# A change to a kernel

A Trainium2 kernel in Tile. Each change is traced through the code before it is run; then its result is given, and at the end why.

## The inputs

From the reference program:

~~~python
D_MODEL = 1024
BATCH = 1
SEQ = 512
DEPTH = 2
D_PLE = 256
HEAD_DIM = 64
N_HEADS_SGU = 4
N_HEADS_RET = 6
N_HEADS_FOX = 6
W_SGU = N_HEADS_SGU * HEAD_DIM
W_RET = N_HEADS_RET * HEAD_DIM
W_FOX = N_HEADS_FOX * HEAD_DIM
D_MIX = W_SGU + W_RET + W_FOX
CHUNK = 128
D_FF = 4 * D_MODEL
CONV_WIDTH = 3
ROPE_BASE = 10000.0
RMS_EPS = 1e-6
IN_SPLIT_SIZES = (W_SGU, W_SGU, W_RET, W_RET, W_RET, W_RET, W_FOX, W_FOX, W_FOX, N_HEADS_FOX)
N_IN = sum(IN_SPLIT_SIZES)
IN_SPLIT_POINTS = tuple(int(v) for v in np.cumsum(IN_SPLIT_SIZES)[:-1])
kernel_name = "hymba_style_sgu_retention_fox_block"
_drawn_inputs = setup_inputs
def setup_inputs(seed: int = 0) -> dict:
    key = jax.random.key(seed)
    ks = jax.random.split(key, 24)
    f32 = jnp.float32
    def nrm(k, shape, scale):
        return jax.random.normal(k, shape, f32) * scale
    def gain(k, shape):
        return 1.0 + 0.05 * jax.random.normal(k, shape, f32)
    return {
        "x": nrm(ks[0], (BATCH, SEQ, D_MODEL), 1.0),
        "p": nrm(ks[1], (DEPTH, BATCH, SEQ, D_PLE), 1.0),
        "positions": jnp.broadcast_to(jnp.arange(SEQ, dtype=jnp.int32)[None, :], (BATCH, SEQ)),
        "mix_pre_g": gain(ks[2], (DEPTH, D_MODEL)),
        "w_in": nrm(ks[3], (DEPTH, D_MODEL, N_IN), D_MODEL ** -0.5),
        "sgu_v_g": gain(ks[4], (DEPTH, N_HEADS_SGU, HEAD_DIM)),
        "sgu_w": nrm(ks[5], (DEPTH, N_HEADS_SGU, CHUNK, CHUNK), CHUNK ** -0.5),
        "sgu_b": 1.0 + 0.01 * jax.random.normal(ks[6], (DEPTH, N_HEADS_SGU, CHUNK), f32),
        "fox_b_f": 3.0 + 0.5 * jax.random.normal(ks[7], (DEPTH, N_HEADS_FOX), f32),
        "w_o": nrm(ks[8], (DEPTH, D_MIX, D_MODEL), D_MIX ** -0.5),
        "mix_post_g": gain(ks[9], (DEPTH, D_MODEL)),
        "ffn_pre_g": gain(ks[10], (DEPTH, D_MODEL)),
        "w_gate": nrm(ks[11], (DEPTH, D_MODEL, D_FF), D_MODEL ** -0.5),
        "w_up": nrm(ks[12], (DEPTH, D_MODEL, D_FF), D_MODEL ** -0.5),
        "conv_w": nrm(ks[13], (DEPTH, CONV_WIDTH, D_FF), CONV_WIDTH ** -0.5),
        "conv_b": nrm(ks[14], (DEPTH, D_FF), 0.01),
        "w_down": nrm(ks[15], (DEPTH, D_FF, D_MODEL), D_FF ** -0.5),
        "ffn_post_g": gain(ks[16], (DEPTH, D_MODEL)),
        "ple_pre_g": gain(ks[17], (DEPTH, D_MODEL)),
        "w_ple_gate": nrm(ks[18], (DEPTH, D_MODEL, D_MODEL), D_MODEL ** -0.5),
        "w_ple_proj": nrm(ks[19], (DEPTH, D_PLE, D_MODEL), D_PLE ** -0.5),
        "ple_post_g": gain(ks[20], (DEPTH, D_MODEL)),
    }
def setup_inputs(seed=0):
    import zlib
    import numpy as np
    out = dict(_drawn_inputs(seed))
    spreads = {}
    factors = {'sgu_v_g': 94.059, 'sgu_b': 200.0, 'conv_b': 8.0, 'ple_pre_g': 4.199, 'fox_b_f': 26.28}
    for name, (base, spread) in spreads.items():
        noise = np.random.default_rng([zlib.crc32(name.encode()), seed]).standard_normal(out[name].shape)
        drawn = base * np.exp(spread * noise) if base else spread * noise
        out[name] = __import__('jax').numpy.asarray(drawn.astype(out[name].dtype))
    for name, factor in factors.items():
        out[name] = (out[name] * factor).astype(out[name].dtype)
    return out
~~~

## The kernel

This version passes the check below.

~~~python
from contextlib import ExitStack
import numpy as np
import concourse.bass as bass
import concourse.tile as tile
from concourse import mybir
F32 = mybir.dt.float32
F32R = mybir.dt.float32r
BF16 = mybir.dt.bfloat16
I32 = mybir.dt.int32
AF = mybir.ActivationFunctionType
ALU = mybir.AluOpType
AX = mybir.AxisListType
P = 128
D = 1024
S = 512
NCH = 4
DEPTH = 2
KB = 8
DFF = 4096
NIN = 3206
EPS = 1e-6
C_U, C_V, C_RQ, C_RK, C_RV, C_RG, C_FQ, C_FK, C_FV, C_FF = 0, 256, 512, 896, 1280, 1664, 2048, 2432, 2816, 3200
MAGIC = 0x5F3759DF - (1 << 22) - (1 << 31)
ROUND = 12582912.0
def two_pi_parts():
    import math
    from decimal import Decimal
    left = Decimal("6.28318530717958647692528676655900576839433879875021")
    parts = []
    for k in range(4):
        m, e = math.frexp(float(left))
        q = math.floor(m * 64) / 64 if k < 3 else m
        c = float(np.float32(math.ldexp(q, e)))
        parts.append(c)
        left -= Decimal(c)
    parts.append(float(np.float32(float(left))))
    return parts
def constants():
    idx = np.arange(P, dtype=np.float64)
    lg = np.log(1.0 - 2.0 ** (-5.0 - np.arange(6, dtype=np.float64)))
    diff = idx[None, :] - idx[:, None]
    decay = np.where(diff >= 0, np.exp(lg[:, None, None] * np.maximum(diff, 0.0)), 0.0) / 8.0
    qdec = np.exp(lg[:, None] * (idx + 1.0))
    kdec = np.exp(lg[:, None] * (P - 1.0 - idx)) / 8.0
    cd = np.exp(lg * P)
    hf = np.repeat(np.arange(2), 64)
    c = {}
    c["ident"] = np.eye(P)
    c["decay"] = decay.transpose(1, 0, 2).reshape(P, 6 * P)
    c["qdec"] = np.stack([qdec[2 * p + hf] for p in range(3)], 1).reshape(P, 3 * P)
    c["kdec"] = kdec.T
    c["cd"] = np.stack([cd[2 * p + hf] for p in range(3)], 1)
    c["invf"] = (10000.0 ** (-np.arange(32, dtype=np.float64) / 32))[np.arange(P) % 32][:, None]
    c["cum"] = np.concatenate([(idx[:, None] <= idx[None, :]).astype(np.float64), np.ones((P, 384))], 1)
    c["mask"] = np.where(idx[None, :] <= idx[:, None], 0.0, -1e30)
    return {k: np.ascontiguousarray(v.astype(np.float32)) for k, v in c.items()}
def body(ctx, tc, a, out, dbg=None):
    nc = tc.nc
    V, A, G, T = nc.vector, nc.scalar, nc.gpsimd, nc.tensor
    cp = ctx.enter_context(tc.tile_pool(name="cp", bufs=1))
    wp = ctx.enter_context(tc.tile_pool(name="wp", bufs=1))
    pp = ctx.enter_context(tc.tile_pool(name="pp", bufs=8, space=bass.MemoryType.PSUM))
    def bank(name="ps"):
        return pp.tile([P, 512], F32, tag="ps", name=name)
    def wk(name, shape=(P, 512), dt=F32):
        return wp.tile(list(shape), dt, tag="wk", name=name, bufs=11)
    def small(name, n, dt=F32, bufs=4):
        return wp.tile([P, n], dt, tag=f"{name}_{n}", name=name, bufs=bufs)
    def const(name, q=G):
        ap = a["c_" + name]
        t = cp.tile(list(ap.shape), F32, name="k_" + name)
        q.dma_start(out=t, in_=ap)
        return t
    x = cp.tile([P, NCH, D], F32, name="x")
    xv = a["x"][0].rearrange("(c p) d -> p c d", p=P)
    for c in range(NCH):
        nc.sync.dma_start(out=x[:, c, :], in_=xv[:, c, :])
    def gain(name, l):
        t = wp.tile([P, D], F32, tag="gbc", name=f"{name}{l}", bufs=2)
        G.dma_start(out=t, in_=a[name][l:l + 1, :].to_broadcast([P, D]))
        return t
    g_first = gain("mix_pre_g", 0)
    ident = const("ident")
    invf = const("invf")
    posi = wk("posi", dt=I32)
    G.dma_start(out=posi, in_=a["positions"][0:1, :].to_broadcast([P, S]))
    mask = wk("mask", (P, P))
    G.dma_start(out=mask, in_=a["c_mask"])
    decay = const("decay")
    qdec = const("qdec")
    kdec = const("kdec")
    cd = const("cd")
    cum = const("cum")
    ident_b = cp.tile([P, P], BF16, name="ident_b")
    mask_b = cp.tile([P, P], BF16, name="mask_b")
    V.tensor_copy(ident_b, ident)
    V.tensor_copy(mask_b, mask)
    sinT = cp.tile([P, S], F32, name="sinT")
    cosT = cp.tile([P, S], F32, name="cosT")
    def rotary_tables():
        ang = wk("ang")
        n = wk("angn")
        V.tensor_copy(ang, posi)
        V.tensor_scalar(out=ang, in0=ang, scalar1=invf[:, 0:1], scalar2=None, op0=ALU.mult)
        V.tensor_scalar(out=n, in0=ang, scalar1=float(1.0 / (2.0 * np.pi)), scalar2=ROUND, op0=ALU.mult, op1=ALU.add)
        V.tensor_scalar(out=n, in0=n, scalar1=-ROUND, scalar2=None, op0=ALU.add)
        for part in two_pi_parts():
            V.scalar_tensor_tensor(out=ang, in0=n, scalar=-part, in1=ang, op0=ALU.mult, op1=ALU.add)
        V.tensor_scalar(out=ang, in0=ang, scalar1=3.1415925, scalar2=-3.1415925, op0=ALU.min, op1=ALU.max)
        A.activation(sinT, ang, AF.Sin)
        V.scalar_tensor_tensor(out=n, in0=ang, scalar=-1.0, in1=ang, op0=ALU.mult, op1=ALU.max)
        V.tensor_scalar(out=n, in0=n, scalar1=-1.0, scalar2=float(np.pi / 2), op0=ALU.mult, op1=ALU.add)
        A.activation(cosT, n, AF.Sin)
    def rstd(parts, n, width=1, eng=None):
        e = eng or V
        vh = small("vh", width)
        if len(parts) == 2:
            e.tensor_tensor(out=vh, in0=parts[0], in1=parts[1], op=ALU.add)
            src = vh
        else:
            src = parts[0]
        e.tensor_scalar(out=vh, in0=src, scalar1=0.5 / n, scalar2=0.5 * EPS, op0=ALU.mult, op1=ALU.add)
        y = small("y", width)
        yi = y.bitcast(I32)
        e.tensor_scalar(out=yi, in0=vh.bitcast(I32), scalar1=1, scalar2=None, op0=ALU.logical_shift_right)
        e.tensor_scalar(out=yi, in0=yi, scalar1=-1, scalar2=MAGIC, op0=ALU.mult, op1=ALU.add)
        t = small("t", width)
        for _ in range(3):
            if width == 1:
                e.tensor_scalar(out=t, in0=y, scalar1=y[:, 0:1], scalar2=vh[:, 0:1], op0=ALU.mult, op1=ALU.mult)
                e.tensor_scalar(out=y, in0=t, scalar1=1.5, scalar2=y[:, 0:1], op0=ALU.subtract, op1=ALU.mult)
            else:
                e.tensor_tensor(out=t, in0=y, in1=y, op=ALU.mult)
                e.tensor_tensor(out=t, in0=t, in1=vh, op=ALU.mult)
                e.scalar_tensor_tensor(out=y, in0=t, scalar=1.5, in1=y, op0=ALU.subtract, op1=ALU.mult)
        return y
    def junk():
        return wp.tile([P, D], BF16, tag="junk", name="junk", bufs=1)
    def split(dst_hi, dst_lo, src):
        A.copy(dst_hi, src)
        V.tensor_tensor(out=dst_lo, in0=src, in1=dst_hi.bitcast(F32), op=ALU.subtract)
    def new_hT():
        return wp.tile([P, 2, KB, S], F32R, tag="hT", name="hT")
    def norm_chunk(c, g, hT):
        ss = small("ss", 1)
        A.activation(junk(), x[:, c, :], AF.Square, accum_out=ss)
        r = rstd([ss], D)
        for hf in range(2):
            cs = slice(hf * 512, hf * 512 + 512)
            h = wk("h")
            V.scalar_tensor_tensor(out=h, in0=x[:, c, cs], scalar=r[:, 0:1], in1=g[:, cs], op0=ALU.mult, op1=ALU.mult)
            ps = bank("hps")
            for k in range(4):
                T.transpose(ps[:, k * P:(k + 1) * P], h[:, k * P:(k + 1) * P], ident)
            pv = ps.rearrange("p (k t) -> p k t", k=4)
            ks, ts = slice(hf * 4, hf * 4 + 4), slice(c * P, c * P + P)
            split(hT[:, 0, ks, ts], hT[:, 1, ks, ts], pv)
    def post_chunk(c, halves, g):
        ss, fg = [], []
        for hf, src in enumerate(halves):
            s1 = small("s1", 1)
            A.activation(junk()[:, 0:512], src, AF.Square, accum_out=s1)
            f = wk("fg")
            V.tensor_tensor(out=f, in0=src, in1=g[:, hf * 512:hf * 512 + 512], op=ALU.mult)
            ss.append(s1)
            fg.append(f)
        r = rstd(ss, D)
        for hf in range(2):
            cs = slice(hf * 512, hf * 512 + 512)
            V.scalar_tensor_tensor(out=x[:, c, cs], in0=fg[hf], scalar=r[:, 0:1], in1=x[:, c, cs], op0=ALU.mult, op1=ALU.add)
    def raw_tile():
        return wp.tile([P, 1024], F32, tag="raw", name="raw", bufs=3)
    def whl_tile():
        return wp.tile([P, 2, 512], F32R, tag="whl", name="whl", bufs=8)
    def fm_unit(w, col):
        raw = raw_tile()
        nc.sync.dma_start(out=raw.rearrange("p (k n) -> p k n", k=KB), in_=w[:, col:col + P].rearrange("(k p) n -> p k n", p=P))
        ts = []
        for hf in range(2):
            t = whl_tile()
            split(t[:, 0, :], t[:, 1, :], raw[:, hf * 512:hf * 512 + 512])
            ts.append(t)
        return lambda k, i: ts[k // 4][:, i, (k % 4) * P:(k % 4) * P + P]
    def tm_units(w, row, col, n, nk):
        units = []
        for k in range(0, nk, 2):
            raw = raw_tile()
            rv = raw.rearrange("p (k n) -> p k n", k=2)
            r0 = row + k * P
            nc.sync.dma_start(out=rv[:, :, 0:n], in_=w[r0:r0 + 2 * P, col:col + n].rearrange("(k p) n -> p k n", p=P))
            for j in range(2):
                t = whl_tile()
                split(t[:, 0, 0:n], t[:, 1, 0:n], rv[:, j, 0:n])
                units.append(t)
        return units
    def mm3(ps, l_hi, l_lo, r_hi, r_lo, first, last):
        T.matmul(ps, lhsT=l_hi, rhs=r_hi, start=first, stop=False)
        T.matmul(ps, lhsT=l_hi, rhs=r_lo, start=False, stop=False)
        T.matmul(ps, lhsT=l_lo, rhs=r_hi, start=False, stop=last)
    def tm_mm(ps, act, k, c, u, n, first, last):
        ts = slice(c * P, c * P + P)
        mm3(ps[:, 0:n], act[:, 0, k, ts], act[:, 1, k, ts], u[:, 0, 0:n], u[:, 1, 0:n], first, last)
    def fm_mm(ps, act, w, t0, t1):
        for k in range(KB):
            mm3(ps[:, t0:t1], w(k, 0), w(k, 1), act[:, 0, k, t0:t1], act[:, 1, k, t0:t1], k == 0, k == KB - 1)
    def tm_chunk_major(act, units, n, done):
        nk = len(units)
        for c in range(NCH):
            ps = bank()
            for k in range(nk):
                tm_mm(ps, act, k, c, units[k], n, k == 0, k == nk - 1)
            done(c, ps)
    def to_concat(cc, blk, o):
        ps = bank("cps")
        for c in range(NCH):
            T.transpose(ps[:, c * P:(c + 1) * P], o[:, c * P:(c + 1) * P], ident)
        split(cc[:, 0, blk, :], cc[:, 1, blk, :], ps)
    def mixers(l, hT):
        w_in = a["w_in"][l]
        big = wp.tile([P, 4096], F32, tag="big", name="mixb")
        a16 = wp.tile([P, 4096], F32, tag="a16", name="mixa")
        rv = big[:, 0:1536].rearrange("p (c n) -> p c n", c=NCH)
        sg = big[:, 1536:3072].rearrange("p (c n) -> p c n", c=NCH)
        au = big[:, 3072:4096].rearrange("p (c n) -> p c n", c=NCH)
        fv = a16[:, 0:1536].rearrange("p (c n) -> p c n", c=NCH)
        av = a16[:, 1536:2560].rearrange("p (c n) -> p c n", c=NCH)
        cst = a16[0:6, 2560:4096].rearrange("p (r t) -> p r t", r=3)
        cc = wp.tile([P, 2, KB, S], F32R, tag="act", name="cc")
        wn = wk("sguw")
        G.dma_start(out=wn.rearrange("p (h s) -> p h s", h=4), in_=a["sgu_w"][l].rearrange("h t s -> t h s"))
        G.affine_select(out=wn, in_=wn, pattern=[[0, 4], [-1, P]], compare_op=ALU.is_ge, fill=0.0, base=0, channel_multiplier=1)
        ps = bank("wtps")
        for h in range(4):
            T.transpose(ps[:, h * P:(h + 1) * P], wn[:, h * P:(h + 1) * P], ident)
        wT = wp.tile([P, 512], F32, tag="wT", name="wT")
        A.copy(wT, ps)
        sb = wk("sgub", (P, P))
        G.dma_start(out=sb[0:4, :], in_=a["sgu_b"][l])
        ps = bank("sbps")
        T.transpose(ps[:, 0:4], sb[0:4, :], ident[0:4, 0:4])
        bT = small("bT", 4, bufs=2)
        V.tensor_copy(bT, ps[:, 0:4])
        gv = wp.tile([P, 256], F32, tag="gv", name="gv")
        G.dma_start(out=gv, in_=a["sgu_v_g"][l].rearrange("h d -> (h d)").unsqueeze(0).to_broadcast([P, 256]))
        fb = small("fb", 6, bufs=2)
        G.dma_start(out=fb, in_=a["fox_b_f"][l:l + 1, :].to_broadcast([P, 6]))
        def uv_done(c, ps):
            A.activation(au[:, c, :], ps[:, 0:256], AF.Gelu_apprx_tanh)
            A.activation(av[:, c, :], ps[:, 256:512], AF.Gelu_apprx_tanh)
        tm_chunk_major(hT, tm_units(w_in, 0, C_U, 512, KB), 512, uv_done)
        tm_chunk_major(hT, tm_units(w_in, 0, C_RV, 384, KB), 384, lambda c, ps: V.tensor_copy(rv[:, c, :], ps[:, 0:384]))
        ss = small("ss16", 16, bufs=2)
        for hf in range(2):
            sq = wk("sq")
            src = a16[:, 1536 + hf * 512:1536 + hf * 512 + 512]
            A.activation(sq, src, AF.Square)
            V.tensor_reduce(out=ss[:, hf * 8:hf * 8 + 8], in_=sq.rearrange("p (g d) -> p g d", d=64), axis=AX.X, op=ALU.add)
        r16 = rstd([ss], 64, 16)
        for c in range(NCH):
            v3 = av[:, c, :].rearrange("p (h d) -> p h d", h=4)
            V.tensor_tensor(out=v3, in0=v3, in1=r16[:, c * 4:c * 4 + 4].unsqueeze(2).to_broadcast([P, 4, 64]), op=ALU.mult)
            V.tensor_tensor(out=av[:, c, :], in0=av[:, c, :], in1=gv, op=ALU.mult)
        oa = [wk("oa") for _ in range(2)]
        for c2 in range(2):
            ps = bank("sps")
            pv = ps.rearrange("p (c h d) -> p c h d", c=2, h=4)
            for c in range(2):
                for h in range(4):
                    T.matmul(pv[:, c, h, :], lhsT=wT[:, h * P:(h + 1) * P], rhs=av[:, c2 * 2 + c, h * 64:h * 64 + 64], start=True, stop=True)
            for h in range(4):
                ov = oa[h // 2].rearrange("p (c s d) -> p c s d", c=NCH, s=2)
                V.scalar_tensor_tensor(
                    out=ov[:, c2 * 2:c2 * 2 + 2, h % 2, :], in0=pv[:, :, h, :], scalar=bT[:, h:h + 1],
                    in1=au[:, c2 * 2:c2 * 2 + 2, h * 64:h * 64 + 64], op0=ALU.add, op1=ALU.mult)
        for b in range(2):
            to_concat(cc, b, oa[b])
        tm_chunk_major(hT, tm_units(w_in, 0, C_RG, 384, KB), 384, lambda c, ps: A.activation(sg[:, c, :], ps[:, 0:384], AF.Silu))
        lf = small("lf", 24)
        lfv = lf.rearrange("p (c h) -> p c h", c=NCH)
        def fv_done(c, ps):
            A.copy(fv[:, c, :], ps[:, 0:384])
            V.tensor_tensor(out=lfv[:, c, :], in0=ps[:, 384:390], in1=fb, op=ALU.add)
        tm_chunk_major(hT, tm_units(w_in, 0, C_FV, 390, KB), 390, fv_done)
        e, z, z2, q = (small(n, 24) for n in ("e", "z", "z2", "q"))
        V.scalar_tensor_tensor(out=e, in0=lf, scalar=-1.0, in1=lf, op0=ALU.mult, op1=ALU.max)
        A.activation(e, e, AF.Exp, scale=-1.0)
        V.tensor_scalar(out=z, in0=e, scalar1=2.0, scalar2=None, op0=ALU.add)
        V.reciprocal(z, z)
        V.tensor_tensor(out=z, in0=z, in1=e, op=ALU.mult)
        V.tensor_tensor(out=z2, in0=z, in1=z, op=ALU.mult)
        V.tensor_scalar(out=q, in0=z2, scalar1=1.0 / 17, scalar2=None, op0=ALU.mult)
        for d in (15, 13, 11, 9, 7, 5, 3):
            V.scalar_tensor_tensor(out=q, in0=q, scalar=1.0 / d, in1=z2, op0=ALU.add, op1=ALU.mult)
        V.scalar_tensor_tensor(out=q, in0=q, scalar=1.0, in1=z, op0=ALU.add, op1=ALU.mult)
        V.tensor_scalar(out=lf, in0=lf, scalar1=0.0, scalar2=None, op0=ALU.min)
        V.scalar_tensor_tensor(out=lf, in0=q, scalar=-2.0, in1=lf, op0=ALU.mult, op1=ALU.add)
        if dbg:
            dbg(f"lf{l}", lf)
        ps = bank("cumps")
        for c in range(NCH):
            T.matmul(ps[0:6, c * P:512], lhsT=lfv[:, c, :], rhs=cum[:, 0:512 - c * P], start=c == 0, stop=c == NCH - 1)
        A.copy(cst[:, 0, :], ps[0:6, :])
        V.memset(cst[:, 1, :], 1.0)
        A.mul(cst[:, 2, :], ps[0:6, :], -1.0)
        def fox_proj(p):
            tiles = []
            for i, c0 in enumerate((C_FQ, C_FK)):
                w = fm_unit(w_in, c0 + p * P)
                ps = bank("fps")
                fm_mm(ps, hT, w, 0, S)
                for s in range(2):
                    t = wk("fq" if i == 0 else "fk")
                    if i == 0:
                        A.mul(t[0:64, :], ps[s * 64:s * 64 + 64, :], 0.125)
                    else:
                        A.copy(t[0:64, :], ps[s * 64:s * 64 + 64, :])
                    h = 2 * p + s
                    G.dma_start(out=t[64:66, :], in_=cst[h:h + 1, i:i + 2, :])
                    tiles.append(t)
            return tiles
        def fox_attend(p, tiles):
            o = wk("fo")
            ov = o.rearrange("p (c s d) -> p c s d", c=NCH, s=2)
            for s in range(2):
                h = 2 * p + s
                q, k = tiles[s], tiles[2 + s]
                nm, den = small("nm", 4), small("den", 4)
                ops = bank("ops")
                for c in range(NCH):
                    n = (c + 1) * P
                    ps = bank("sps")
                    T.matmul(ps[:, 0:n], lhsT=q[0:66, c * P:n], rhs=k[0:66, 0:n], start=True, stop=False)
                    T.matmul(ps[:, c * P:n], lhsT=ident_b, rhs=mask_b, start=False, stop=True)
                    V.tensor_reduce(out=nm[:, c:c + 1], in_=ps[:, 0:n], axis=AX.X, op=ALU.max, negate=True)
                    e = wk("pe")
                    A.activation(e[:, 0:n], ps[:, 0:n], AF.Exp, bias=nm[:, c:c + 1], accum_out=den[:, c:c + 1])
                    tp = bank("tps")
                    for j in range(c + 1):
                        T.transpose(tp[:, j * P:(j + 1) * P], e[:, j * P:(j + 1) * P], ident)
                    et = wk("pt")
                    (A.copy if c % 2 else V.tensor_copy)(et[:, 0:n], tp[:, 0:n])
                    for j in range(c + 1):
                        T.matmul(ops[:, c * 64:c * 64 + 64], lhsT=et[:, j * P:(j + 1) * P], rhs=fv[:, j, h * 64:h * 64 + 64], start=j == 0, stop=j == c)
                V.reciprocal(den, den)
                V.tensor_tensor(out=ov[:, :, s, :], in0=ops[:, 0:256].rearrange("p (c d) -> p c d", c=NCH), in1=den.unsqueeze(2).to_broadcast([P, NCH, 64]), op=ALU.mult)
            to_concat(cc, 5 + p, o)
        def ret_proj(p):
            res = []
            for c0 in (C_RQ, C_RK):
                w = fm_unit(w_in, c0 + p * P)
                ps = bank("rps")
                fm_mm(ps, hT, w, 0, S)
                r, m = wk("rr"), wk("rm")
                for s in (0, 64):
                    A.mul(r[s:s + 32, :], ps[s + 32:s + 64, :], -1.0)
                    A.copy(r[s + 32:s + 64, :], ps[s:s + 32, :])
                V.tensor_tensor(out=m, in0=ps, in1=cosT, op=ALU.mult)
                V.tensor_tensor(out=r, in0=r, in1=sinT, op=ALU.mult)
                V.tensor_tensor(out=m, in0=m, in1=r, op=ALU.add)
                res.append(m)
            return res
        def ret_core(p, q, k):
            inn = []
            for s in range(2):
                fs = slice(s * 64, s * 64 + 64)
                ps = bank("ips")
                for c in range(NCH):
                    T.matmul(ps[:, c * P:(c + 1) * P], lhsT=k[fs, c * P:(c + 1) * P], rhs=q[fs, c * P:(c + 1) * P], start=True, stop=True)
                t = wk("inn")
                h = 2 * p + s
                V.tensor_tensor(out=t.rearrange("p (c t) -> p c t", c=NCH), in0=ps.rearrange("p (c t) -> p c t", c=NCH),
                                in1=decay[:, h * P:(h + 1) * P].unsqueeze(1).to_broadcast([P, NCH, P]), op=ALU.mult)
                inn.append(t)
            ps = bank("kps")
            for c in range(NCH - 1):
                T.transpose(ps[:, c * P:(c + 1) * P], k[:, c * P:(c + 1) * P], ident)
            kt = wk("kt")
            for s in range(2):
                h = 2 * p + s
                kv = kt[:, 0:384].rearrange("p (c s d) -> p c s d", c=3, s=2)[:, :, s, :]
                V.tensor_scalar(out=kv, in0=ps[:, 0:384].rearrange("p (c s d) -> p c s d", c=3, s=2)[:, :, s, :], scalar1=kdec[:, h:h + 1], scalar2=None, op0=ALU.mult)
            qd = wk("qd")
            V.tensor_tensor(out=qd.rearrange("p (c t) -> p c t", c=NCH), in0=q.rearrange("p (c t) -> p c t", c=NCH),
                            in1=qdec[:, p * P:(p + 1) * P].unsqueeze(1).to_broadcast([P, NCH, P]), op=ALU.mult)
            kvp = bank("kvps")
            for c in range(NCH - 1):
                for s in range(2):
                    h = 2 * p + s
                    T.matmul(kvp[s * 64:s * 64 + 64, c * 64:c * 64 + 64], lhsT=kt[:, c * P + s * 64:c * P + s * 64 + 64], rhs=rv[:, c, h * 64:h * 64 + 64], start=True, stop=True)
            R = wk("R")
            V.tensor_copy(R[:, 0:64], kvp[:, 0:64])
            for c in (1, 2):
                V.scalar_tensor_tensor(out=R[:, c * 64:c * 64 + 64], in0=R[:, c * 64 - 64:c * 64], scalar=cd[:, p:p + 1], in1=kvp[:, c * 64:c * 64 + 64], op0=ALU.mult, op1=ALU.add)
            ops = [bank("rops") for _ in range(2)]
            for c in range(NCH):
                for s in range(2):
                    h = 2 * p + s
                    fs = slice(s * 64, s * 64 + 64)
                    dst = ops[s][:, c * 64:c * 64 + 64]
                    T.matmul(dst, lhsT=inn[s][:, c * P:(c + 1) * P], rhs=rv[:, c, h * 64:h * 64 + 64], start=True, stop=c == 0)
                    if c:
                        T.matmul(dst, lhsT=qd[fs, c * P:(c + 1) * P], rhs=R[fs, c * 64 - 64:c * 64], start=False, stop=True)
            sq = wk("rsq")
            for s in range(2):
                A.activation(sq[:, s * 256:s * 256 + 256], ops[s][:, 0:256], AF.Square)
            ss = small("ss8", 8, bufs=2)
            V.tensor_reduce(out=ss, in_=sq.rearrange("p (g d) -> p g d", d=64), axis=AX.X, op=ALU.add)
            r8 = rstd([ss], 64, 8)
            o = wk("ro")
            ov = o.rearrange("p (c s d) -> p c s d", c=NCH, s=2)
            sv = sg[:, :, p * P:(p + 1) * P].rearrange("p c (s d) -> p c s d", s=2)
            for s in range(2):
                V.tensor_tensor(out=ov[:, :, s, :], in0=ops[s][:, 0:256].rearrange("p (c d) -> p c d", c=NCH), in1=r8[:, s * 4:s * 4 + 4].unsqueeze(2).to_broadcast([P, NCH, 64]), op=ALU.mult)
            V.tensor_tensor(out=ov, in0=ov, in1=sv, op=ALU.mult)
            to_concat(cc, 2 + p, o)
        f0 = fox_proj(0)
        r0 = ret_proj(0)
        fox_attend(0, f0)
        f1 = fox_proj(1)
        ret_core(0, *r0)
        fox_attend(1, f1)
        r1 = ret_proj(1)
        f2 = fox_proj(2)
        ret_core(1, *r1)
        fox_attend(2, f2)
        r2 = ret_proj(2)
        ret_core(2, *r2)
        if dbg:
            dbg(f"cc{l}", cc.bitcast(F32))
        return cc
    def out_proj(l, cc, g, nxt):
        w = a["w_o"][l]
        order = (0, 1, 5, 6, 7, 2, 3, 4)
        first = [bank("wo0") for _ in range(NCH)]
        for i, k in enumerate(order):
            raw = raw_tile()
            nc.sync.dma_start(out=raw[:, 0:512], in_=w[k * P:(k + 1) * P, 0:512])
            u = whl_tile()
            split(u[:, 0, :], u[:, 1, :], raw[:, 0:512])
            for c in range(NCH):
                tm_mm(first[c], cc, k, c, u, 512, i == 0, i == KB - 1)
        def done(c, ps):
            post_chunk(c, (first[c], ps), g)
            nxt(c)
        tm_chunk_major(cc, tm_units(w, 0, 512, 512, KB), 512, done)
    def ffn(l, hT, g, nxt):
        cpar = wk("cpar")
        G.dma_start(out=cpar[0:96, 0:P], in_=a["conv_w"][l].rearrange("j (b f) -> (j b) f", f=P))
        G.dma_start(out=cpar[96:128, 0:P], in_=a["conv_b"][l].rearrange("(b f) -> b f", f=P))
        ps = bank("cpps")
        T.transpose(ps[:, 0:P], cpar[:, 0:P], ident)
        cw = wp.tile([P, 4, 32], F32, tag="cw", name="cw")
        V.tensor_copy(cw, ps[:, 0:P].rearrange("p (j b) -> p j b", j=4))
        facc = wp.tile([P, NCH, D], F32, tag="big", name="facc")
        for q in range(4):
            act = wp.tile([P, 2, KB, S], F32R, tag="act", name="act")
            def finish(b, gps, ups):
                B = q * KB + b
                cv = wk("cv")
                A.activation(cv, gps, AF.Identity, bias=cw[:, 3, B:B + 1], scale=cw[:, 2, B:B + 1])
                V.scalar_tensor_tensor(out=cv[:, 1:S], in0=gps[:, 0:S - 1], scalar=cw[:, 1, B:B + 1], in1=cv[:, 1:S], op0=ALU.mult, op1=ALU.add)
                V.scalar_tensor_tensor(out=cv[:, 2:S], in0=gps[:, 0:S - 2], scalar=cw[:, 0, B:B + 1], in1=cv[:, 2:S], op0=ALU.mult, op1=ALU.add)
                A.activation(cv, cv, AF.Gelu_apprx_tanh)
                V.tensor_tensor(out=cv, in0=cv, in1=ups, op=ALU.mult)
                split(act[:, 0, b, :], act[:, 1, b, :], cv)
            b = 0
            if q == 0:
                ws = []
                for b in range(2):
                    ws.append(fm_unit(a["w_gate"][l], b * P))
                    ws.append(fm_unit(a["w_up"][l], b * P))
                pss = [bank("gu") for _ in range(4)]
                for t0 in (0, 256):
                    for w, ps in zip(ws, pss):
                        fm_mm(ps, hT, w, t0, t0 + 256)
                finish(0, pss[0], pss[1])
                finish(1, pss[2], pss[3])
                b = 2
            while b < KB:
                col = (q * KB + b) * P
                w = fm_unit(a["w_gate"][l], col)
                gps = bank("gps")
                fm_mm(gps, hT, w, 0, S)
                w = fm_unit(a["w_up"][l], col)
                ups = bank("ups")
                fm_mm(ups, hT, w, 0, S)
                finish(b, gps, ups)
                b += 1
            wd = a["w_down"][l]
            for hf in range(2):
                cs = slice(hf * 512, hf * 512 + 512)
                if q == 3 and hf == 1:
                    def done(c, ps):
                        V.tensor_tensor(out=facc[:, c, 512:1024], in0=ps, in1=facc[:, c, 512:1024], op=ALU.add)
                        post_chunk(c, (facc[:, c, 0:512], facc[:, c, 512:1024]), g)
                        nxt(c)
                    tm_chunk_major(act, tm_units(wd, q * 1024, 512, 512, KB), 512, done)
                    continue
                units = tm_units(wd, q * 1024, hf * 512, 512, KB)
                banks = [bank("dn") for _ in range(NCH)]
                for k in range(KB):
                    for c in range(NCH):
                        tm_mm(banks[c], act, k, c, units[k], 512, k == 0, k == KB - 1)
                for c in range(NCH):
                    if q == 0:
                        A.copy(facc[:, c, cs], banks[c])
                    else:
                        V.tensor_tensor(out=facc[:, c, cs], in0=banks[c], in1=facc[:, c, cs], op=ALU.add)
    def ple_embed(l):
        pT = [wk("pT", (P, 512), F32R) for _ in range(4)]
        for c2 in range(2):
            pr = wk("pr")
            prv = pr.rearrange("p (c n) -> p c n", c=2)
            G.dma_start(out=prv, in_=a["p"][l, 0, c2 * 256:c2 * 256 + 256, :].rearrange("(c p) n -> p c n", p=P))
            for k in range(2):
                ps = bank("pps")
                for c in range(2):
                    T.transpose(ps[:, c * P:(c + 1) * P], prv[:, c, k * P:(k + 1) * P], ident)
                ts = slice(c2 * 256, c2 * 256 + 256)
                split(pT[2 * k][:, ts], pT[2 * k + 1][:, ts], ps[:, 0:256])
        e = wp.tile([P, NCH, D], F32, tag="a16", name="e")
        for hf in range(2):
            units = tm_units(a["w_ple_proj"][l], 0, hf * 512, 512, 2)
            for c in range(NCH):
                ps = bank("eps")
                ts = slice(c * P, c * P + P)
                for k in range(2):
                    mm3(ps, pT[2 * k][:, ts], pT[2 * k + 1][:, ts], units[k][:, 0, :], units[k][:, 1, :], k == 0, k == 1)
                A.copy(e[:, c, hf * 512:hf * 512 + 512], ps)
        return e
    def ple(l, hT, e, g, nxt):
        w = a["w_ple_gate"][l]
        sums = {}
        for hf in range(2):
            cs = slice(hf * 512, hf * 512 + 512)
            def done(c, ps):
                sgm = wk("sgm")
                A.activation(sgm, ps, AF.Sigmoid)
                V.tensor_tensor(out=e[:, c, cs], in0=e[:, c, cs], in1=sgm, op=ALU.mult)
                if hf:
                    post_chunk(c, (e[:, c, 0:512], e[:, c, 512:1024]), g)
                    nxt(c)
            tm_chunk_major(hT, tm_units(w, 0, hf * 512, 512, KB), 512, done)
    ov = out[0].rearrange("(c p) d -> p c d", p=P)
    hT = new_hT()
    for c in range(NCH):
        norm_chunk(c, g_first, hT)
    rotary_tables()
    for l in range(DEPTH):
        cc = mixers(l, hT)
        g_post, g_pre = gain("mix_post_g", l), gain("ffn_pre_g", l)
        hT = new_hT()
        out_proj(l, cc, g_post, lambda c: norm_chunk(c, g_pre, hT))
        if dbg:
            dbg(f"x1_{l}", x)
        g_post, g_pre2 = gain("ffn_post_g", l), gain("ple_pre_g", l)
        hT2 = None
        holder = {}
        def after_ffn(c):
            if "h" not in holder:
                holder["h"] = new_hT()
            norm_chunk(c, g_pre2, holder["h"])
        ffn(l, hT, g_post, after_ffn)
        if dbg:
            dbg(f"x2_{l}", x)
        e = ple_embed(l)
        g_post = gain("ple_post_g", l)
        if l + 1 < DEPTH:
            g_pre3 = gain("mix_pre_g", l + 1)
            nh = {}
            def after_ple(c):
                if "h" not in nh:
                    nh["h"] = new_hT()
                norm_chunk(c, g_pre3, nh["h"])
            ple(l, holder["h"], e, g_post, after_ple)
            hT = nh["h"]
        else:
            ple(l, holder["h"], e, g_post, lambda c: nc.sync.dma_start(out=ov[:, c, :], in_=x[:, c, :]))
_INS = ["x", "p", "positions", "mix_pre_g", "w_in", "sgu_v_g", "sgu_w", "sgu_b", "fox_b_f", "w_o", "mix_post_g",
        "ffn_pre_g", "w_gate", "w_up", "conv_w", "conv_b", "w_down", "ffn_post_g", "ple_pre_g", "w_ple_gate",
        "w_ple_proj", "ple_post_g"]
def kernel(**inputs):
    import concourse.bacc as _bacc
    from concourse.bass_utils import run_bass_kernel_spmd as _run
    nc = _bacc.Bacc("TRN2", target_bir_lowering=False, num_devices=1)
    arrays, aps = {}, {}
    given = {n: np.ascontiguousarray(inputs[n]) for n in _INS}
    given.update({"c_" + n: v for n, v in constants().items()})
    for n, v in given.items():
        arrays[f"in_{n}_dram"] = v
        aps[n] = nc.dram_tensor(f"in_{n}_dram", v.shape, mybir.dt.from_np(v.dtype), kind="ExternalInput").ap()
    out = nc.dram_tensor("out_0_dram", (1, S, D), F32, kind="ExternalOutput").ap()
    with tile.TileContext(nc) as tc:
        with ExitStack() as ctx:
            body(ctx, tc, aps, out)
    r = _run(nc, [arrays], core_ids=[0])
    return r.results[0]["out_0_dram"]
~~~

## The check

Each version is built for the chip and then run in the instruction-level simulator with its race detector on. The run must end, and the outputs must be finite and agree with the reference within bounds. A version can fail by a data race, a semaphore race, a deadlock, NaN or inf, wrong values, a read of memory that it has not written, or a refusal by the build. The simulator fills memory that was never written with NaN and refuses most reads of bytes that still belong to an earlier tile. Tile gives a tile its slot at its first write; tiles of one tag take their slots in the order in which the code first writes them, while other ready work may be reordered; a deadlock over slots is found when the kernel is built.

## Change 1, to the kernel above

~~~diff
--- before.py
+++ after.py
@@ -22,6 +22,212 @@
 C_U, C_V, C_RQ, C_RK, C_RV, C_RG, C_FQ, C_FK, C_FV, C_FF = 0, 256, 512, 896, 1280, 1664, 2048, 2432, 2816, 3200
 MAGIC = 0x5F3759DF - (1 << 22) - (1 << 31)
 ROUND = 12582912.0
+class Plan:
+    HOP = 90
+    RATE = {"PE": 2.4, "ACT": 1.4, "DVE": 0.96, "POOL": 0.5}
+    FIXED = {"PE": 4, "ACT": 160, "DVE": 68, "POOL": 100, "SP": 60}
+    def __init__(self):
+        self.ops = []
+        self.tiles = {}
+        self.offset = 0
+    def pool(self, pool):
+        plan = self
+        def tile_(shape, dt, tag, name, bufs):
+            t = pool.tile(shape, dt, tag=tag, name=name, bufs=bufs)
+            plan.tiles[t.tensor.name] = [tag, bufs, [], 0]
+            return t
+        return tile_
+    def engine(self, name, eng):
+        plan = self
+        class Engine:
+            def __getattr__(self, method):
+                def record(*args, **kw):
+                    plan.record(name, getattr(eng, method), method, args, kw)
+                return record
+        return Engine()
+    @staticmethod
+    def region(ap):
+        dims = [tuple(d) for d in ap.ap]
+        step, parts = dims[0]
+        p0, f0 = divmod(ap.offset, step) if step else (0, ap.offset)
+        runs = [(f0, f0 + 1)]
+        for st, n in reversed(dims[1:]):
+            if st == 0 or n == 1:
+                continue
+            lo, hi = runs[0]
+            if len(runs) == 1 and st <= hi - lo:
+                runs = [(lo, hi + st * (n - 1))]
+            else:
+                runs = [(a + i * st, b + i * st) for i in range(n) for a, b in runs]
+        return p0, p0 + parts, runs
+    @staticmethod
+    def overlap(a, b):
+        if a[0] >= b[1] or b[0] >= a[1]:
+            return False
+        return any(x0 < y1 and y0 < x1 for x0, x1 in a[2] for y0, y1 in b[2])
+    def record(self, engine, fn, method, args, kw):
+        i = len(self.ops)
+        outs, ins = [], []
+        first = True
+        for k, v in [(None, v) for v in args] + list(kw.items()):
+            if not isinstance(v, bass.AP):
+                continue
+            is_out = k in ("out", "accum_out") or (k is None and first)
+            if k is None:
+                first = False
+            (outs if is_out else ins).append(v)
+        deps, news, used = set(), [], []
+        for aps, write in ((ins, False), (outs, True)):
+            for ap in aps:
+                name = ap.tensor.name
+                if name not in self.tiles:
+                    continue
+                t = self.tiles[name]
+                used.append(name)
+                if not t[2]:
+                    news.append(name)
+                r = self.region(ap)
+                for j, w, q in t[2]:
+                    if (write or w) and j != i and j not in deps and self.overlap(r, q):
+                        deps.add(j)
+                t[2].append((i, write, r))
+        self.ops.append((engine, fn, args, kw, deps, news, used, self.cost(engine, method, outs, ins, kw), i + self.offset))
+    def cost(self, engine, method, outs, ins, kw):
+        if "dma" in method:
+            n = 4.0
+            for d in outs[0].shape:
+                n *= d
+            return self.FIXED["SP"], n
+        n = 1
+        for d in outs[0].shape[1:]:
+            n *= d
+        if method in ("tensor_reduce",):
+            n = 1
+            for d in ins[0].shape[1:]:
+                n *= d
+        c = self.FIXED[engine]
+        if engine == "PE":
+            if method == "transpose":
+                return 108, 0
+            dt = kw["lhsT"].dtype
+            if dt == F32R:
+                return max(n, 256) / 2.4 + 2, 0
+            return n * (4 if dt == F32 else 1) / 2.4 + 4, 0
+        rate = self.RATE[engine]
+        if method == "reciprocal":
+            rate /= 8
+        if engine == "DVE" and method in ("tensor_copy",) and bass.MemoryType.PSUM not in str(ins[0].space):
+            rate *= 2
+        return c + n / rate, 0
+    def issue(self):
+        import heapq
+        ops = self.ops
+        n = len(ops)
+        left = [0] * n
+        users = [[] for _ in range(n)]
+        for i, o in enumerate(ops):
+            left[i] = len(o[4])
+            for j in o[4]:
+                users[j].append(i)
+        uses = {}
+        for o in ops:
+            for t in set(o[6]):
+                uses[t] = uses.get(t, 0) + 1
+        fifo, slots = {}, {}
+        for o in ops:
+            for t in o[5]:
+                tag, bufs = self.tiles[t][0], self.tiles[t][1]
+                fifo.setdefault(tag, []).append(t)
+                slots.setdefault(tag, [0] * bufs)
+        head = {tag: 0 for tag in fifo}
+        ready_at = [0.0] * n
+        names = ("PE", "ACT", "DVE", "POOL", "SP")
+        free = {e: 0.0 for e in names}
+        waiting = {e: [] for e in names}
+        ready = {e: [] for e in names}
+        done_at = [0.0] * n
+        dma_free = 0.0
+        order = []
+        parked = {}
+        finish = []
+        def offer(i, now):
+            o = ops[i]
+            at = ready_at[i]
+            for t in o[5]:
+                tag = self.tiles[t][0]
+                if fifo[tag][head[tag]] != t:
+                    parked.setdefault(tag, []).append(i)
+                    return
+                if not slots[tag]:
+                    parked.setdefault(tag, []).append(i)
+                    return
+            for t in o[5]:
+                tag = self.tiles[t][0]
+                at = max(at, heapq.heappop(slots[tag]))
+                head[tag] += 1
+            heapq.heappush(waiting[o[0]], (max(at, now), o[8], i))
+            for t in o[5]:
+                unpark(self.tiles[t][0], now)
+        def unpark(tag, now):
+            for k in sorted(parked.pop(tag, [])):
+                offer(k, now)
+        def complete(i, now):
+            for t in set(ops[i][6]):
+                uses[t] -= 1
+                if not uses[t]:
+                    tag = self.tiles[t][0]
+                    heapq.heappush(slots[tag], now)
+                    unpark(tag, now)
+            for j in users[i]:
+                if ops[i][0] != "PE" or ops[j][0] != "PE":
+                    release(j, now)
+        def release(j, now):
+            left[j] -= 1
+            ready_at[j] = max(ready_at[j], now)
+            if not left[j]:
+                offer(j, now)
+        for i in range(n):
+            if not left[i]:
+                offer(i, 0.0)
+        now = 0.0
+        while len(order) < n:
+            progress = False
+            for e in names:
+                while waiting[e] and waiting[e][0][0] <= now:
+                    _, pr, i = heapq.heappop(waiting[e])
+                    heapq.heappush(ready[e], (pr, i))
+                if ready[e] and free[e] <= now:
+                    _, i = heapq.heappop(ready[e])
+                    busy, nbytes = ops[i][7]
+                    free[e] = now + busy
+                    end = now + busy + self.HOP
+                    if nbytes:
+                        dma_free = max(dma_free, now + 700) + nbytes / 330.0
+                        end = dma_free + 1400
+                    order.append(i)
+                    heapq.heappush(finish, (end, i))
+                    if e == "PE":
+                        for j in users[i]:
+                            if ops[j][0] == "PE":
+                                release(j, now + busy)
+                    progress = True
+            if progress:
+                continue
+            nxt = [finish[0][0]] if finish else []
+            for e in names:
+                if ready[e]:
+                    nxt.append(free[e])
+                elif waiting[e]:
+                    nxt.append(max(free[e], waiting[e][0][0]))
+            t = min(x for x in nxt)
+            now = max(now, t)
+            while finish and finish[0][0] <= now:
+                _, i = heapq.heappop(finish)
+                complete(i, now)
+        self.span = now
+        for i in order:
+            o = ops[i]
+            o[1](*o[2], **o[3])
 def two_pi_parts():
     import math
     from decimal import Decimal
@@ -56,27 +262,30 @@
     return {k: np.ascontiguousarray(v.astype(np.float32)) for k, v in c.items()}
 def body(ctx, tc, a, out, dbg=None):
     nc = tc.nc
-    V, A, G, T = nc.vector, nc.scalar, nc.gpsimd, nc.tensor
+    plan = Plan()
+    V, A, G, T, SY = (plan.engine(n, e) for n, e in (
+        ("DVE", nc.vector), ("ACT", nc.scalar), ("POOL", nc.gpsimd), ("PE", nc.tensor), ("SP", nc.sync)))
     cp = ctx.enter_context(tc.tile_pool(name="cp", bufs=1))
     wp = ctx.enter_context(tc.tile_pool(name="wp", bufs=1))
     pp = ctx.enter_context(tc.tile_pool(name="pp", bufs=8, space=bass.MemoryType.PSUM))
+    cpt, wpt, ppt = plan.pool(cp), plan.pool(wp), plan.pool(pp)
     def bank(name="ps"):
-        return pp.tile([P, 512], F32, tag="ps", name=name)
+        return ppt([P, 512], F32, tag="ps", name=name, bufs=8)
     def wk(name, shape=(P, 512), dt=F32):
-        return wp.tile(list(shape), dt, tag="wk", name=name, bufs=11)
+        return wpt(list(shape), dt, tag="wk", name=name, bufs=11)
     def small(name, n, dt=F32, bufs=4):
-        return wp.tile([P, n], dt, tag=f"{name}_{n}", name=name, bufs=bufs)
+        return wpt([P, n], dt, tag=f"{name}_{n}", name=name, bufs=bufs)
     def const(name, q=G):
         ap = a["c_" + name]
-        t = cp.tile(list(ap.shape), F32, name="k_" + name)
+        t = cpt(list(ap.shape), F32, tag="k_" + name, name="k_" + name, bufs=1)
         q.dma_start(out=t, in_=ap)
         return t
-    x = cp.tile([P, NCH, D], F32, name="x")
+    x = cpt([P, NCH, D], F32, tag="x", name="x", bufs=1)
     xv = a["x"][0].rearrange("(c p) d -> p c d", p=P)
     for c in range(NCH):
-        nc.sync.dma_start(out=x[:, c, :], in_=xv[:, c, :])
+        SY.dma_start(out=x[:, c, :], in_=xv[:, c, :])
     def gain(name, l):
-        t = wp.tile([P, D], F32, tag="gbc", name=f"{name}{l}", bufs=2)
+        t = wpt([P, D], F32, tag="gbc", name=f"{name}{l}", bufs=2)
         G.dma_start(out=t, in_=a[name][l:l + 1, :].to_broadcast([P, D]))
         return t
     g_first = gain("mix_pre_g", 0)
@@ -91,12 +300,12 @@
     kdec = const("kdec")
     cd = const("cd")
     cum = const("cum")
-    ident_b = cp.tile([P, P], BF16, name="ident_b")
-    mask_b = cp.tile([P, P], BF16, name="mask_b")
+    ident_b = cpt([P, P], BF16, tag="ident_b", name="ident_b", bufs=1)
+    mask_b = cpt([P, P], BF16, tag="mask_b", name="mask_b", bufs=1)
     V.tensor_copy(ident_b, ident)
     V.tensor_copy(mask_b, mask)
-    sinT = cp.tile([P, S], F32, name="sinT")
-    cosT = cp.tile([P, S], F32, name="cosT")
+    sinT = cpt([P, S], F32, tag="sinT", name="sinT", bufs=1)
+    cosT = cpt([P, S], F32, tag="cosT", name="cosT", bufs=1)
     def rotary_tables():
         ang = wk("ang")
         n = wk("angn")
@@ -135,12 +344,12 @@
                 e.scalar_tensor_tensor(out=y, in0=t, scalar=1.5, in1=y, op0=ALU.subtract, op1=ALU.mult)
         return y
     def junk():
-        return wp.tile([P, D], BF16, tag="junk", name="junk", bufs=1)
+        return wpt([P, D], BF16, tag="junk", name="junk", bufs=1)
     def split(dst_hi, dst_lo, src):
         A.copy(dst_hi, src)
         V.tensor_tensor(out=dst_lo, in0=src, in1=dst_hi.bitcast(F32), op=ALU.subtract)
     def new_hT():
-        return wp.tile([P, 2, KB, S], F32R, tag="hT", name="hT")
+        return wpt([P, 2, KB, S], F32R, tag="hT", name="hT", bufs=1)
     def norm_chunk(c, g, hT):
         ss = small("ss", 1)
         A.activation(junk(), x[:, c, :], AF.Square, accum_out=ss)
@@ -169,12 +378,12 @@
             cs = slice(hf * 512, hf * 512 + 512)
             V.scalar_tensor_tensor(out=x[:, c, cs], in0=fg[hf], scalar=r[:, 0:1], in1=x[:, c, cs], op0=ALU.mult, op1=ALU.add)
     def raw_tile():
-        return wp.tile([P, 1024], F32, tag="raw", name="raw", bufs=3)
+        return wpt([P, 1024], F32, tag="raw", name="raw", bufs=3)
     def whl_tile():
-        return wp.tile([P, 2, 512], F32R, tag="whl", name="whl", bufs=8)
+        return wpt([P, 2, 512], F32R, tag="whl", name="whl", bufs=8)
     def fm_unit(w, col):
         raw = raw_tile()
-        nc.sync.dma_start(out=raw.rearrange("p (k n) -> p k n", k=KB), in_=w[:, col:col + P].rearrange("(k p) n -> p k n", p=P))
+        SY.dma_start(out=raw.rearrange("p (k n) -> p k n", k=KB), in_=w[:, col:col + P].rearrange("(k p) n -> p k n", p=P))
         ts = []
         for hf in range(2):
             t = whl_tile()
@@ -187,7 +396,7 @@
             raw = raw_tile()
             rv = raw.rearrange("p (k n) -> p k n", k=2)
             r0 = row + k * P
-            nc.sync.dma_start(out=rv[:, :, 0:n], in_=w[r0:r0 + 2 * P, col:col + n].rearrange("(k p) n -> p k n", p=P))
+            SY.dma_start(out=rv[:, :, 0:n], in_=w[r0:r0 + 2 * P, col:col + n].rearrange("(k p) n -> p k n", p=P))
             for j in range(2):
                 t = whl_tile()
                 split(t[:, 0, 0:n], t[:, 1, 0:n], rv[:, j, 0:n])
@@ -217,22 +426,22 @@
         split(cc[:, 0, blk, :], cc[:, 1, blk, :], ps)
     def mixers(l, hT):
         w_in = a["w_in"][l]
-        big = wp.tile([P, 4096], F32, tag="big", name="mixb")
-        a16 = wp.tile([P, 4096], F32, tag="a16", name="mixa")
+        big = wpt([P, 4096], F32, tag="big", name="mixb", bufs=1)
+        a16 = wpt([P, 4096], F32, tag="a16", name="mixa", bufs=1)
         rv = big[:, 0:1536].rearrange("p (c n) -> p c n", c=NCH)
         sg = big[:, 1536:3072].rearrange("p (c n) -> p c n", c=NCH)
         au = big[:, 3072:4096].rearrange("p (c n) -> p c n", c=NCH)
         fv = a16[:, 0:1536].rearrange("p (c n) -> p c n", c=NCH)
         av = a16[:, 1536:2560].rearrange("p (c n) -> p c n", c=NCH)
         cst = a16[0:6, 2560:4096].rearrange("p (r t) -> p r t", r=3)
-        cc = wp.tile([P, 2, KB, S], F32R, tag="act", name="cc")
+        cc = wpt([P, 2, KB, S], F32R, tag="act", name="cc", bufs=1)
         wn = wk("sguw")
         G.dma_start(out=wn.rearrange("p (h s) -> p h s", h=4), in_=a["sgu_w"][l].rearrange("h t s -> t h s"))
         G.affine_select(out=wn, in_=wn, pattern=[[0, 4], [-1, P]], compare_op=ALU.is_ge, fill=0.0, base=0, channel_multiplier=1)
         ps = bank("wtps")
         for h in range(4):
             T.transpose(ps[:, h * P:(h + 1) * P], wn[:, h * P:(h + 1) * P], ident)
-        wT = wp.tile([P, 512], F32, tag="wT", name="wT")
+        wT = wpt([P, 512], F32, tag="wT", name="wT", bufs=1)
         A.copy(wT, ps)
         sb = wk("sgub", (P, P))
         G.dma_start(out=sb[0:4, :], in_=a["sgu_b"][l])
@@ -240,7 +449,7 @@
         T.transpose(ps[:, 0:4], sb[0:4, :], ident[0:4, 0:4])
         bT = small("bT", 4, bufs=2)
         V.tensor_copy(bT, ps[:, 0:4])
-        gv = wp.tile([P, 256], F32, tag="gv", name="gv")
+        gv = wpt([P, 256], F32, tag="gv", name="gv", bufs=1)
         G.dma_start(out=gv, in_=a["sgu_v_g"][l].rearrange("h d -> (h d)").unsqueeze(0).to_broadcast([P, 256]))
         fb = small("fb", 6, bufs=2)
         G.dma_start(out=fb, in_=a["fox_b_f"][l:l + 1, :].to_broadcast([P, 6]))
@@ -434,7 +643,7 @@
         first = [bank("wo0") for _ in range(NCH)]
         for i, k in enumerate(order):
             raw = raw_tile()
-            nc.sync.dma_start(out=raw[:, 0:512], in_=w[k * P:(k + 1) * P, 0:512])
+            SY.dma_start(out=raw[:, 0:512], in_=w[k * P:(k + 1) * P, 0:512])
             u = whl_tile()
             split(u[:, 0, :], u[:, 1, :], raw[:, 0:512])
             for c in range(NCH):
@@ -449,11 +658,11 @@
         G.dma_start(out=cpar[96:128, 0:P], in_=a["conv_b"][l].rearrange("(b f) -> b f", f=P))
         ps = bank("cpps")
         T.transpose(ps[:, 0:P], cpar[:, 0:P], ident)
-        cw = wp.tile([P, 4, 32], F32, tag="cw", name="cw")
+        cw = wpt([P, 4, 32], F32, tag="cw", name="cw", bufs=1)
         V.tensor_copy(cw, ps[:, 0:P].rearrange("p (j b) -> p j b", j=4))
-        facc = wp.tile([P, NCH, D], F32, tag="big", name="facc")
+        facc = wpt([P, NCH, D], F32, tag="big", name="facc", bufs=1)
         for q in range(4):
-            act = wp.tile([P, 2, KB, S], F32R, tag="act", name="act")
+            act = wpt([P, 2, KB, S], F32R, tag="act", name="act", bufs=1)
             def finish(b, gps, ups):
                 B = q * KB + b
                 cv = wk("cv")
@@ -518,7 +727,7 @@
                     T.transpose(ps[:, c * P:(c + 1) * P], prv[:, c, k * P:(k + 1) * P], ident)
                 ts = slice(c2 * 256, c2 * 256 + 256)
                 split(pT[2 * k][:, ts], pT[2 * k + 1][:, ts], ps[:, 0:256])
-        e = wp.tile([P, NCH, D], F32, tag="a16", name="e")
+        e = wpt([P, NCH, D], F32, tag="a16", name="e", bufs=1)
         for hf in range(2):
             units = tm_units(a["w_ple_proj"][l], 0, hf * 512, 512, 2)
             for c in range(NCH):
@@ -575,7 +784,8 @@
             ple(l, holder["h"], e, g_post, after_ple)
             hT = nh["h"]
         else:
-            ple(l, holder["h"], e, g_post, lambda c: nc.sync.dma_start(out=ov[:, c, :], in_=x[:, c, :]))
+            ple(l, holder["h"], e, g_post, lambda c: SY.dma_start(out=ov[:, c, :], in_=x[:, c, :]))
+    plan.issue()
 _INS = ["x", "p", "positions", "mix_pre_g", "w_in", "sgu_v_g", "sgu_w", "sgu_b", "fox_b_f", "w_o", "mix_post_g",
         "ffn_pre_g", "w_gate", "w_up", "conv_w", "conv_b", "w_down", "ffn_post_g", "ple_pre_g", "w_ple_gate",
         "w_ple_proj", "ple_post_g"]
~~~

### Trace

1. The diff, in order.
   - `Plan` is new. `pool` wraps tile creation, `record` stores calls with their dependencies, `cost` prices them, and `issue` runs a model schedule and then makes the real calls in model order.
   - In `body`, V, A, G, T and SY become recorders, and the constant tiles, `x`, `ident_b`, `mask_b`, `sinT` and `cosT` come from `cpt` with tag = name, bufs=1.
   - `bank`, `wk`, `small`, `gain`, `junk`, `new_hT`, `raw_tile` and `whl_tile` keep shape, tag and bufs through `wpt`/`ppt`.
   - The `nc.sync` loads and stores become `SY`.
   - In `mixers` and later, `big`, `a16`, `act`, `wT`, `gv`, `cw`, `facc` and `e` get the pool's default bufs=1 spelled out.
   - `plan.issue()` ends the body.

2. Space. Every tag keeps its shape and its count: wk 11, raw 3, whl 8, PSUM 8 × 2 KiB = 8 banks. Nothing grows.

3. Are operands classified correctly? `T.matmul(ps, lhsT=..., rhs=...)` puts `ps` in `outs` through `k is None and first`. `A.activation(junk(), x..., accum_out=ss)` puts `junk` and `ss` in `outs` and `x` in `ins`. `bias`, `scale` and `scalar1` tiles are APs and land in `ins`. `affine_select` and `dma_start` use `out=`. All writers and readers of tiles are seen.

4. Is `region` exact? For `ps[:, 128:256]` it gives p0=0, 128 partitions and run (128,256). For `t[64:66, :]` the offset 64×512 gives p0=64 and run (0,512). For `ov[:, :, s, :]` the d dim gives a 64-wide run, and the c dim with step 128 > 64 expands to four runs. Bitcasts are between 4-byte types only. Byte overlap is computed correctly for both memories.

5. Can the model deadlock or give slots out of order? `offer` demands `fifo[tag][head[tag]] == t`, and `fifo` is built in recorded first-use order. The lowest unissued operation has all its dependencies done, and later tiles of its tag cannot have taken a slot ahead of it, so it finds the slot that sequential code would find. A slot comes back in `complete` only after all recorded uses, so every emitted first write follows the old tile's uses. This suspicion closes.

6. `cost` evaluates `bass.MemoryType.PSUM not in str(ins[0].space)`. This needs the memory type to behave as a string. Its definition is not printed, so no verdict rests on it. Unique tensor names for repeated `name=` values are likewise not printed.

7. Does `deps` capture everything that the source order protected? An edge needs `self.overlap(r, q)`, that is, byte overlap. The Trainium skill, "PSUM — Partial Sum Buffer", states that a `first_mm` matmul clears the written-bits of the whole 2 KiB bank over the quadrants it writes, and that a later non-first matmul onto a cleared column overwrites instead of adding. Groups in disjoint columns of one bank therefore depend on each other through bits that `region` does not model. The groups in question are in `cumps`, the early FFN tiles, `fox_attend` and `ret_core`.

8. `cumps`: columns c*128:512 for c=0..3 all overlap and only c=0 starts. The chain is preserved, so this one is safe.

9. FFN, q=0: columns 0:256 and 256:512 share each of four banks, 24 matmuls per group. The second group starts once hT chunks 2 and 3 exist. Its index is higher, so it cuts in only if the first group stalls, for example because a weight half for k≥4 is late. The weights split while the norm chain of chunk 3 is still running, which makes interleaving unlikely but not excluded by any edge.

10. `fox_attend`: group c writes `ops[:, c*64:c*64+64]`, start at j=0. Each group waits for its whole `et`, then its links run back to back by index. If the ACT copy for c=3 finished before the DVE copy for c=2, group 2 could cut into group 3. That needs DVE late by roughly one exp, four transposes and a copy. It is possible but rare.

11. `ret_core`, the accumulating banks. For each c and s: `T.matmul(dst, lhsT=inn[s]..., start=True, stop=c == 0)`, then if c: `T.matmul(dst, lhsT=qd..., rhs=R[fs, c*64-64:c*64], start=False, stop=True)`. For s=0, c=1 writes columns 64:128, c=2 writes 128:192 and c=3 writes 192:256. No edge joins c=1's second matmul to c=2's first. The starting matmuls need `inn` and `rv`, which exist early. The accumulating ones need `R`, a DVE chain: copy for c=1, then two `scalar_tensor_tensor`.

12. By hand in the model, from the end of `kt` with DVE otherwise idle. An fp32 64-column matmul costs 64*4/2.4+4 ≈ 110. The six `kvp` matmuls run 90 to 750, the c=0 starts run to 970, the c=1 s=0 start runs to 1080. DVE runs `qd` (68+512/0.96 ≈ 600) to 600, then the R copy to about 735, visible at 825. The second R is visible near 960. On this schedule, which also takes PE to have lower-index work until `kt` is visible, each accumulation finds its data and the source order survives.

13. With other DVE work. If the first R slice is not visible by about 1190, PE has done both c=1 starts and picks the next lowest ready index, the c=2 s=0 start. The margin is about 365 ns. One 512-wide DVE operation costs about 600 ns: a weight `split` or a `tensor_reduce` of `fox_attend`. `fox_attend(0)` and the splits of `fox_proj(1)` precede `ret_core(0)` and win on index whenever ready. Each 90 ns hop in the R chain also lets a higher-index operation take DVE. There are six `ret_core` calls, each with two such danger points per bank.

14. Consequence of one such slip on a chip: bank s holds inn·rv for c=1 with bits set, the c=2 start clears all 512 columns' bits, and c=1's qd·R matmul then overwrites columns 64:128. The inner-chunk part of that retention chunk is gone. On a chip values stay finite, `rstd` normalises them, and they reach `cc` and the residual. `plan.issue()` emits this as program order, and the operations come from one engine on disjoint bytes, so no race or NaN follows.

15. Weighing. Slot order, operand roles and byte dependencies hold. The gap is the bank-wide clear missing from `record`. Whether it bites depends on the model's DVE load, with `ret_core` the most exposed place. The forecast is wrong finite values. If the order happens to survive, the riskiest access is c=2's start ahead of c=1's accumulation, and only the index priority would keep it back.

Verdict before the run: it gives wrong values (chance of passing: 36 in 100).

### Result

The version deadlocked.

~~~text
DeadlockException: Deadlock detected!
Tile mixa_1208 (needed by I-2277, InstMemset from kernel.py::230) is waiting for a slot of tag 'a16' of pool 'wp' (bufs=1); all of that tag's slots are held by mixa_119.
Tile ffn_post_g0_568 (needed by I-4227, InstDMACopy from kernel.py::230) is waiting for a slot of tag 'gbc' of pool 'wp' (bufs=2); all of that tag's slots are held by ffn_pre_g0_458, mix_post_g0_457.
Tile fk_286 (needed by I-3014, InstDMACopy from kernel.py::230) is waiting for a slot of tag 'wk' of pool 'wp' (bufs=11); all of that tag's slots are held by cpar_1659, cpar_570, fk_221, fk_222, fk_285, fq_215, fq_216, fq_279, fq_280, fq_361, fq_362.
Tile whl_358 (needed by I-3255, InstTensorCopy from kernel.py::230) is waiting for a slot of tag 'whl' (without tag= or offset=, a tile's tag is its name) of pool 'wp' (bufs=8); all of that tag's slots are held by whl_276, whl_277, whl_282, whl_283, whl_346, whl_347, whl_352, whl_353.
Tile raw_433 (needed by I-3284, InstDMACopy from kernel.py::230) is waiting for a slot of tag 'raw' (without tag= or offset=, a tile's tag is its name) of pool 'wp' (bufs=3); all of that tag's slots are held by raw_357, raw_363, raw_427.
If the tiles on a line above must be live at the same time, raise bufs= for their tag or give some of them another tag.
  line 803, in kernel: with tile.TileContext(nc) as tc:
~~~

## Trying a fix

The message's first line says mixa_1208, reached by a Memset (I-2277), wants the one a16 slot while mixa_119 holds it. `record` puts a tile in `news` only at its first recorded access, so only that operation passes the slot gate in `offer`. Layer 1's `V.memset(cst[:, 1, :], 1.0)` overlaps no earlier write of its tile, has no edge, and is issued from time 0, ahead of layer 0's remaining uses. The second `cpar` DMA, rows 96:128, escapes likewise: cpar_570 and cpar_1659 both sit on the wk line. The cause is the change's `self.overlap(r, q)` test. One repair is to place every later access behind the slot-claiming one. Doing it in `record` covers every tag. The same test omits the bank-wide clear of step 7, so PE writes to one tile need edges too.

~~~diff
--- before.py
+++ after.py
@@ -89,5 +89,6 @@
                 r = self.region(ap)
                 for j, w, q in t[2]:
-                    if (write or w) and j != i and j not in deps and self.overlap(r, q):
+                    if (write or w) and j != i and j not in deps and (
+                            j == t[2][0][0] or (engine == "PE" and self.ops[j][0] == "PE") or self.overlap(r, q)):
                         deps.add(j)
                 t[2].append((i, write, r))
~~~

The Memset and the second `cpar` DMA now follow the operation that claims their slot, and slots return only after all recorded uses. PE writes to one PSUM tile keep source order, so a start cannot cut into an open group. All new edges point backwards. In `ple` the new hT must wait for the old one: six hps banks plus one product bank fit in eight. The remaining risk is an alias whose tensor name `record` does not know. Chance of passing: 80 in 100.

The patched version passed the check.

The run bears out the slot cause: the build ends and the check passes, though the patched version was not run on a chip. The patch cures the deadlock and keeps the planner. It orders somewhat more than needed: disjoint writes wait for the claiming operation to complete in the model, and independent PE writes to one bank lose their freedom. The PE clause was not tested alone, so the bank-wide fault is not shown to have occurred.

## Why change 1 failed

Tile gives a slot at the first write in the order in which `issue` emits the calls, and tiles of one tag keep that order. `offer` gates only the operation in `o[5]`, the first recorded use, so the first recorded use is sure to be the first emitted one only where every later access is ordered after it.

The DMA into `t[64:66, :]` is a third such write: it needs `cst` but not the copy into rows 0 to 63 that claims the slot. With the query and key tiles and both `cpar` tiles, it helps to fill all 11 `wk` slots. `fv` and `cst` in layer 0's `mixa` likely stay in use because attention finds no `wk` slot, and `a16` has one slot.

Before the change, source order put the claiming use of each such tile ahead of its other writes.

On a chip. The build stops while the instructions are being ordered, so no program exists and nothing reaches a chip.

The trace in hindsight. Step 5 went wrong. It said that "every emitted first write follows the old tile's uses", assuming that the first recorded use is also the first emitted one. `for t in o[5]` beside `self.overlap(r, q)` shows otherwise, before any run. Its claim that the lowest unissued operation always finds a slot fails too: in `ple`, the new `hT` is first written while later chunks still read the old one.

Step 15 repeated the error with "Slot order, operand roles and byte dependencies hold": slot order does not hold, and the forecast of wrong finite values missed the deadlock.

Step 12 dropped a hop. The second R operation waits until 825 for the first, ends near 960 and is visible near 1050.

Step 6's doubtful expression did not stop the failing run, which reached Tile's scheduling.

The patched version orders PE writes within one bank, so the bad order of steps 7 to 14 can no longer be emitted there. No run had the slot edges without those PE edges, so whether that order would have arisen is not shown.

To carry over. When a kernel's calls are recorded and re-emitted by a home-made scheduler, test slot admission against every operation that can touch a tile first, especially writes to disjoint parts with no data dependency, such as a memset or a second DMA.
